# A change to a kernel

A Trainium2 kernel in raw Bass. Each change is traced through the code before it is run; then its result is given, and at the end why.

## The inputs

From the reference program:

~~~python
D_MODEL = 2048
BATCH = 1
SEQ = 512
DEPTH = 1
N_MIXERS = 3
D_INNER = D_MODEL
DIFF_HEADS = 8
DIFF_QK_DIM = D_INNER // (2 * DIFF_HEADS)
DIFF_V_DIM = 2 * DIFF_QK_DIM
MOBA_HEADS = 16
MOBA_HEAD_DIM = D_INNER // MOBA_HEADS
MOBA_BLOCK = 256
MOBA_TOPK = 3
MOBA_Q_CHUNK = 32
FOX_HEADS = 16
FOX_HEAD_DIM = D_INNER // FOX_HEADS
FORGET_W_SCALE = 0.1
FORGET_B_MIN = 2.0
FORGET_B_MAX = 5.0
REL_BUCKETS = 32
REL_MAX_DIST = 128
REL_HEADS = 16
Q_BLOCK = 128
LN_EPS = 1e-5
RMS_EPS = 1e-5
NEG = -1e30
DN_ALPHA = (2.0 * DEPTH) ** 0.25
DN_BETA = (8.0 * DEPTH) ** -0.25
kernel_name = "hybrid_diff_moba_fox_deepnorm"
~~~

The reference program's inputs, by name, type and shape:

~~~text
x: float32 [1, 512, 2048]
rel_bias: float32 [32, 16]
w_in_0: float32 [2048, 8192]
lam_q1_0: float32 [128]
lam_k1_0: float32 [128]
lam_q2_0: float32 [128]
lam_k2_0: float32 [128]
subln_g_0: float32 [256]
w_out_0: float32 [2048, 2048]
ln_g_0: float32 [2048]
ln_b_0: float32 [2048]
w_in_1: float32 [2048, 8192]
w_out_1: float32 [2048, 2048]
ln_g_1: float32 [2048]
ln_b_1: float32 [2048]
w_in_2: float32 [2048, 8208]
b_f_2: float32 [16]
w_out_2: float32 [2048, 2048]
ln_g_2: float32 [2048]
ln_b_2: float32 [2048]
w_in_3: float32 [2048, 8192]
lam_q1_3: float32 [128]
lam_k1_3: float32 [128]
lam_q2_3: float32 [128]
lam_k2_3: float32 [128]
subln_g_3: float32 [256]
w_out_3: float32 [2048, 2048]
ln_g_3: float32 [2048]
ln_b_3: float32 [2048]
~~~

## The kernel

This version passes the check below. Parts that the changes do not touch are left out, as marked.

~~~python
from contextlib import ExitStack
import math
import concourse.bass as bass
import numpy as np
from concourse import mybir
ALU = mybir.AluOpType
ACT = mybir.ActivationFunctionType
F32 = mybir.dt.float32
F32R = mybir.dt.float32r
P = 128
SEQ = 512
D = 2048
PAIRS = 8
PW = D // PAIRS
HD = PW // 2
ST = SEQ // P
XK = 2
KT = D // P
X_UNITS = [slice(0, 1), slice(1, 2), *(slice(k, k + XK) for k in range(2, KT, XK))]
QK = 4
QUARTERS = 4 * 4
VZ = 2 * 4
VK = KT // (QUARTERS - VZ)
QE = QK * PW
EARLY = 4
RING = 4
LEAD = RING - 1
B = 32
A_TILES = ST * (ST + 1) // 2
A_EARLY = A_TILES - ST
NC = 512
HC = NC // 2
CHUNKS = D // NC
OK = QE // NC
OQ = KT // OK
BUCKETS = 32
BIAS_W = 640
WARM = 8
SCALE = float(HD) ** -0.5
LAM_INIT = 0.8 - 0.6 * math.exp(-0.3 * 0)
ALPHA = 2.0 ** 0.25
EPS = 1e-5
MASKED = -1e30
LOWEST = -3.0e38
def diff_layer(nc, x, rel_bias, lam_q1, lam_k1, lam_q2, lam_k2, subln_g, ln_g, ln_b, x_cols, w_in_tiles,
               w_out_tiles, out):
    with ExitStack() as ctx:
        def sb(name, shape, dt=F32):
            return ctx.enter_context(nc.sbuf_tensor(name, shape, dt))
        def sem(name):
            return ctx.enter_context(nc.semaphore(name))
        xg_split = sb("xg_split", [P, 2, KT, SEQ], F32R)
        big = sb("big", [P, D * ST])
        r_rows = big[:].rearrange("p (s d) -> p s d", s=ST)
# ... lines 55 to 78 left out
        ln_g_all, ln_b_all = scratch[:, 0:D], scratch[:, D:2 * D]
        bias = sb("bias", [P, 2, SEQ])
        x_res = sb("x_res", [P, ST, NC])
        z_rows = x_res[:, 0:2].rearrange("p a (b e) -> p (a b) e", e=PW)
        ident = sb("ident", [P, P])
# ... lines 84 to 99 left out
        o_scale = sb("o_scale", [P, ST])
        stats = sb("stats", [P, ST, CHUNKS, 6])
        mean_var = sb("mean_var", [P, ST, 2])
        var_eps = sb("var_eps", [P, ST])
        r_std = sb("r_std", [P, ST])
        shift = sb("shift", [P, ST])
        line_dram = nc.dram_tensor("bias_lines", (16, BIAS_W), F32, kind="Internal")
        bias_dram = nc.dram_tensor("bias_by_distance", (16, P, BIAS_W), F32, kind="Internal")
        proj = ctx.enter_context(nc.psum_tensor("proj", [P, 4, 512], F32))
        att = ctx.enter_context(nc.psum_tensor("att", [P, 4, 512], F32))
        def score_tile(p, t):
            banks = proj if first_pair(p) else att
            if t == 0:
                return banks[:, 2].rearrange("p (h l s) -> p h l s", h=2, l=2)
            return banks[:, 3].rearrange("p (h s) -> p h s", h=2) if t == 1 else banks[:, 2 * t - 4:2 * t - 2]
        def first_pair(p):
            return isinstance(p, int) and p == 0
        def vz_banks(p):
            return att if first_pair(p) else proj
        av = att[:, 2:4].rearrange("p b (l e) -> p b l e", l=2)
        g_banks, b_banks = proj, att
        diag, neg_ident = bias[:, 0, 0:P], bias[:, 1, 0:P]
        offset_banks = [att[:, 1, 0:HC], att[:, 2, 0:HC], proj[:, 1, 0:HC], proj[:, 2, 0:HC], proj[:, 3, 0:HC]]
        def bank_cols(banks, cols):
            return banks[:, cols.start // NC:cols.stop // NC].rearrange("p b n -> p (b n)")
        x_loaded = [sem(f"x_loaded{i}") for i in range(len(X_UNITS))]
        raw_loaded = [sem(f"raw_loaded{i}") for i in range(RING)]
        small_loaded = sem("small_loaded")
        sub_loaded = sem("sub_loaded")
        table_loaded = sem("table_loaded")
        line_stored = sem("line_stored")
# ... lines 131 to 133 left out
        ln_loaded = sem("ln_loaded")
        out_stored = sem("out_stored")
        first_x_hi = sem("first_x_hi")
        ident_zero = sem("ident_zero")
        ident_ready = sem("ident_ready")
        rows_weighted = sem("rows_weighted")
        last_weighted = sem("last_weighted")
        neg_ready = sem("neg_ready")
        diag_ready = sem("diag_ready")
        offsets_done = sem("offsets_done")
        half_ready = sem("half_ready")
        consts_ready = sem("consts_ready")
        bias_line_ready = sem("bias_line_ready")
        lam_step = sem("lam_step")
        sub_ready = sem("sub_ready")
        lam_sums = sem("lam_sums")
# ... lines 150 to 176 left out
        max_ready = sem("max_ready")
# ... lines 178 to 197 left out
        tile_done = sem("tile_done")
        r_ready = sem("r_ready")
        stats_ready = sem("stats_ready")
        mv_ready = sem("mv_ready")
        var_ready = sem("var_ready")
        r_std_ready = sem("r_std_ready")
        shift_ready = sem("shift_ready")
        act_normed = sem("act_normed")
        pool_scaled = sem("pool_scaled")
        pool_rows_ready = sem("pool_rows_ready")
        centred = sem("centred")
        ln_moved = sem("ln_moved")
        rows_ready = sem("rows_ready")
        TOTAL = PAIRS * QUARTERS
        def ring(n):
            return n % RING
        def chunk_part(p, j):
            if first_pair(p):
                return (j - QK) % 2, (j - QK) // 2 + 1
            return j // QK, j % QK
        def a_tiles(t):
            return slice(t * (t + 1) // 2, (t + 1) * (t + 2) // 2)
        def turned_a(t):
            return aT_late if t == ST - 1 else aT_early[:, a_tiles(t)]
        def x_unit_of(k):
            return next(i for i, tiles in enumerate(X_UNITS) if tiles.start <= k < tiles.stop)
        FIRST = [slice(0, PW), slice(PW, 2 * PW)]
        SECOND = slice(2 * PW, QE)
        def split_view(n_static, part):
            return w_split[:, ring(n_static), part]
        def out_split_view(n, part):
            return w_late[:, n - LAST, part] if LAST <= n < LAST + RING else split_view(n, part)
        def out_splits(c, i):
            n = TOTAL + c * OQ + i + LEAD
            if n < LAST:
                return [n]
            return {LAST: [LAST, LAST + 1, LAST + 2], LAST + 1: [LAST + 3, LAST + 4],
                    LAST + 2: [LAST + 5, LAST + 6], LAST + 3: [LAST + 7]}.get(n, [])
        def load_res(eng, c):
            eng.dma_start(x_res[:], x[0, :, c * NC:(c + 1) * NC].rearrange("(s p) d -> p s d", p=P)
                          ).then_inc(res_loaded, 16)
        block = ctx.enter_context(nc.Block())
        @block.sync
        def _(sp):
            def load_x(i):
                tiles = X_UNITS[i]
                sp.dma_start(x_raw[:, tiles], x_cols[:, tiles]).then_inc(x_loaded[i], 16)
            def load_in(p, j):
                if not (first_pair(p) and j < RING):
                    sp.wait_ge(w_ready, p * QUARTERS + (j - RING + 1))
                tile = p * QUARTERS + j
                sp.dma_start(w_raw[:, ring(j)], w_in_tiles[bass.ds(tile * P, P), :]
                             ).then_inc(raw_loaded[ring(j)], 16)
            def load_out(c, i):
                n = TOTAL + c * OQ + i
                tile = c * OQ + i
                sp.wait_ge(w_ready, n - RING + 1)
                sp.dma_start(w_raw[:, ring(n)], w_out_tiles[tile * P:(tile + 1) * P, :]
                             ).then_inc(raw_loaded[ring(n)], 16)
            load_x(0)
            sp.dma_start(w_raw[:, 0, 0:2 * PW], w_in_tiles[0:P, 0:2 * PW]).then_inc(first_loaded, 16)
            sp.dma_start(w_raw[:, 0, SECOND], w_in_tiles[0:P, SECOND]).then_inc(raw_loaded[0], 16)
            load_x(1)
            sp.dma_start(w_raw[:, 1, 0:2 * PW], w_in_tiles[P:2 * P, 0:2 * PW]).then_inc(third_loaded, 16)
            sp.dma_start(w_raw[:, 1, SECOND], w_in_tiles[P:2 * P, SECOND]).then_inc(raw_loaded[1], 16)
            load_x(2)
            load_in(0, 2)
            load_in(0, 3)
            load_x(3)
            load_x(4)
            load_in(0, 4)
            load_x(5)
            load_x(6)
            sp.dma_start(table[:], rel_bias.rearrange("b h -> h b"),
                         allow_slow_non_contiguous=True).then_inc(table_loaded, 16)
            for i, vec in enumerate((lam_q1, lam_q2, lam_k1, lam_k2)):
                sp.dma_start(lam_vecs[:, i], vec.unsqueeze(0).to_broadcast([P, HD])).then_inc(small_loaded, 16)
            for e in range(2):
                sp.dma_start(sub_raw[:, e:e + 1], subln_g[e * P:(e + 1) * P].unsqueeze(1)).then_inc(sub_loaded, 16)
            for j in range(5, QUARTERS):
                load_in(0, j)
                if j == 5:
                    load_x(7)
                    load_x(8)
            with sp.Fori(1, PAIRS) as p:
                for j in range(QUARTERS):
                    load_in(p, j)
            for c in range(CHUNKS):
                for i in range(OQ):
                    load_out(c, i)
                if c == 1:
                    sp.wait_ge(g_ready, PAIRS)
                    sp.dma_start(ln_g_all, ln_g.unsqueeze(0).to_broadcast([P, D])).then_inc(ln_loaded, 16)
                    sp.dma_start(ln_b_all, ln_b.unsqueeze(0).to_broadcast([P, D])).then_inc(ln_loaded, 16)
            for s in range(ST):
                for i, cols in enumerate(vector_stores(s)):
                    sp.wait_ge(rows_ready, len(VECTOR_PIECES) * s + i + 1)
                    sp.dma_start(out[0, s * P:(s + 1) * P, cols], r_rows[:, s, cols]).then_inc(out_stored, 16)
            sp.wait_ge(out_stored, 16 * (len(VECTOR_PIECES) + len(POOL_PIECES)) * ST)
        @block.gpsimd
        def _(pool):
            nc.gpsimd.memset(minus_half[:], -0.5).then_inc(consts_ready, 1)
            def spread_bias(p):
                heads = slice(2 * p, 2 * p + 2)
                pool.dma_start(bias_dram.ap()[heads].rearrange("h q w -> q h w"),
                               line_dram.ap()[heads].unsqueeze(0).to_broadcast([P, 2, BIAS_W])).then_inc(bias_spread, 16)
            nc.gpsimd.memset(bias_line[:, SEQ:BIAS_W], MASKED).then_inc(bias_line_ready, 1)
            pool.wait_ge(table_loaded, 16)
            for bucket, cols in BUCKET_RUNS:
                nc.gpsimd.tensor_copy(bias_line[:, cols],
                                      table[:, bucket:bucket + 1].to_broadcast([16, cols.stop - cols.start])
                                      ).then_inc(bias_line_ready, 1)
            pool.wait_ge(bias_line_ready, len(BUCKET_RUNS) + 1)
            pool.dma_start(line_dram.ap(), bias_line).then_inc(line_stored, 16)
            pool.wait_ge(line_stored, 16)
            spread_bias(0)
            pool.wait_ge(consts_ready, 1)
            nc.gpsimd.memset(ident[:], 0.0).then_inc(ident_zero, 1)
            pool.wait_ge(ident_zero, 1)
            nc.gpsimd.affine_select(out=ident[:], in_=ident[:], compare_op=ALU.not_equal, fill=1.0, base=0,
                                    pattern=[[-1, P]], channel_multiplier=1).then_inc(ident_ready, 1)
            for p in range(PAIRS):
                pool.wait_ge(bias_spread, 16 * (p + 1))
                if p:
                    pool.wait_ge(max_ready, 2 * ST * p)
                pool.dma_start(bias[:], bass.AP(bias_dram, 2 * p * P * BIAS_W + P - 1,
                                                [[BIAS_W - 1, P], [P * BIAS_W, 2], [1, SEQ]])).then_inc(bias_loaded, 16)
                if p + 1 < PAIRS:
                    spread_bias(p + 1)
                for t in range(ST):
                    n = ST * p + t + 1
                    pool.wait_ge(sq_ready, n)
                    nc.gpsimd.tensor_scalar(mean_sq[:, t:t + 1], sq_sum[:, t:t + 1], 1.0 / PW, EPS,
                                            ALU.mult, ALU.add).then_inc(mean_ready, 1)
                    pool.wait_ge(mean_ready, n)
                    nc.gpsimd.tensor_tensor(rms[:, t:t + 1], mean_sq[:, t:t + 1], minus_half[:],
                                            ALU.pow).then_inc(rms_ready, 1)
            for s in range(ST):
                pool.wait_ge(var_ready, s + 1)
                nc.gpsimd.tensor_tensor(r_std[:, s:s + 1], var_eps[:, s:s + 1], minus_half[:],
                                        ALU.pow).then_inc(r_std_ready, 1)
                if s == ST - 1:
                    part = r_rows[:, s, POOL_PIECES[0]]
                    pool.wait_ge(diag_ready, 1)
                    nc.gpsimd.tensor_tensor(part, part, ln_g_all[:, POOL_PIECES[0]], ALU.mult).then_inc(last_weighted, 1)
                for i, cols in enumerate(pool_pieces(s)):
                    part = r_rows[:, s, cols]
                    pool.wait_ge(act_normed, len(POOL_PIECES) * s + i + 1)
                    nc.gpsimd.tensor_tensor(part, part, ln_g_all[:, cols], ALU.mult).then_inc(pool_scaled, 1)
                    pool.wait_ge(pool_scaled, len(POOL_PIECES) * s + i + 1)
                    nc.gpsimd.tensor_tensor(part, part, ln_b_all[:, cols], ALU.add).then_inc(pool_rows_ready, 1)
        @block.scalar
        def _(act):
            def split_hi_at(p, j):
                a = j + LEAD
                act.wait_ge(raw_loaded[ring(a)], p * (16 * QUARTERS // RING) + 16 * (a // RING + 1))
                if not (first_pair(p) and j == 0):
                    act.wait_ge(quarter_done, p * QUARTERS + j)
                nc.scalar.activation(split_view(a, 0), w_raw[:, ring(a)], ACT.Copy).then_inc(w_hi, 1)
            def xT_split(i):
                act.wait_ge(x_loaded[i], 16)
                nc.scalar.activation(xg_split[:, 0, X_UNITS[i]], x_raw[:, X_UNITS[i]], ACT.Copy).then_inc(xT_hi, 1)
            def q_chunk(p):
                act.wait_ge(quarter_done, VZ + 1 if first_pair(p) else p * QUARTERS + QK)
                nc.scalar.activation(qT[:, 0], proj[:, 0:2], ACT.Copy, scale=SCALE).then_inc(q_hi, 1)
            def k_chunk(p):
                act.wait_ge(quarter_done, VZ + 2 if first_pair(p) else p * QUARTERS + VZ)
                for e in range(2):
                    nc.scalar.activation(kT[:, 0, e], proj[:, 2 + e], ACT.Copy).then_inc(k_hi, 1)
            def vz_tiles(p):
                for s in range(ST):
                    if s < ST - 1:
                        act.wait_ge(vz_done, p * (ST - 1) + s + 1)
                    else:
                        act.wait_ge(quarter_done, (p + 1) * QUARTERS)
                    src = vz_banks(p)[:, s]
                    nc.scalar.activation(silu_z[:, s], src[:, PW:2 * PW], ACT.Exp, scale=-1.0)
                    nc.scalar.activation(z_rows[:, s], src[:, PW:2 * PW], ACT.Copy)
                    nc.scalar.activation(v[:, 0, s], src[:, 0:PW], ACT.Copy).then_inc(vz_hi, 1)
            def exps(p, t):
                act.wait_ge(neg_max_ready, p * ST + t + 1)
                for h in range(2):
                    e = logits[:, h, 0:(t + 1) * P]
                    nc.scalar.activation(e, e, ACT.Exp, bias=neg_max[:, h:h + 1],
                                         accum_out=row_sum[:, h:h + 1]).then_inc(exp_ready, 1)
            def aT_split(p, t):
                if not (first_pair(p) and t < 2):
                    act.wait_ge(av_done, p * ST + t - 1)
                act.wait_ge(aT_done, 2 * p + (1 if t < ST - 1 else 2))
                nc.scalar.activation(aT[:, t % 2, 0, 0:(t + 1) * P], turned_a(t).rearrange("p n c -> p (n c)"),
                                     ACT.Copy).then_inc(aT_hi, 1)
            def copy_low(p, t):
                if t == 0:
                    act.wait_ge(aT_done, 2 * p + 2)
                act.wait_ge(av_done, p * ST + t + 1)
                nc.scalar.activation(gated[:, t], av[:, t % 2, 1], ACT.Copy).then_inc(low_copied, 1)
            def norm(p, t):
                act.wait_ge(o_ready, p * ST + t + 1)
                nc.scalar.activation(sq_junk[t % 2], gated[:, t], ACT.Square, scale=inv_sum[:, t, 0:1],
                                     accum_out=sq_sum[:, t:t + 1]).then_inc(sq_ready, 1)
            def g_copy(p):
                act.wait_ge(nT_done, p + 1)
                for e in range(2):
                    dst = g[:, bass.ds(p * 2 + e, 1)]
                    last = nc.scalar.activation(dst.rearrange("p k (t s) -> p (k t) s", t=ST), gT[:, :, e], ACT.Copy,
                                                scale=sub_g[:, e:e + 1])
                last.then_inc(g_ready, 1)
            def late_steps(p, j):
                tiles = AV_STEPS.get(j - 1, ())
                for t in tiles:
                    copy_low(p, t)
                if j == 1:
                    aT_split(p, 2)
                    aT_split(p, 3)
                for t in tiles:
                    norm(p, t)
                if j == 6:
                    g_copy(p)
# ... lines 416 to 429 left out
            def g_early_hi():
                act.wait_ge(g_ready, PAIRS - 1)
                act.wait_ge(scores_done, PAIRS * ST)
                for i in range(EARLY // 2):
                    nc.scalar.activation(g_early[:, 0, 2 * i:2 * i + 2], g[:, 2 * i:2 * i + 2],
                                         ACT.Copy).then_inc(g_hi, 1)
            def first_split(i):
                act.wait_ge(raw_loaded[i], 16)
                nc.scalar.activation(split_view(i, 0), w_raw[:, i], ACT.Copy).then_inc(w_hi, 1)
            def second_split(i):
                act.wait_ge(raw_loaded[i], 16)
                nc.scalar.activation(w_split[:, i, 0, SECOND], w_raw[:, i, SECOND], ACT.Copy).then_inc(w_hi, 1)
# ... lines 442 to 471 left out
            def g_split_hi(i):
                if i == OQ - 1:
                    act.wait_ge(g_ready, PAIRS)
                else:
                    act.wait_ge(g_ready, PAIRS - 1)
                act.wait_ge(quarter_done, TOTAL)
                nc.scalar.activation(xg_split[:, 0, 2 * i:2 * i + 2], g[:, 2 * i:2 * i + 2],
                                     ACT.Copy).then_inc(g_hi, 1)
            for c in range(CHUNKS):
                for i in range(OQ):
                    if c == 0 and i in G_STEPS:
                        g_split_hi(G_STEPS[i])
                    for n in out_splits(c, i):
# ... lines 485 to 487 left out
                        elif n >= LAST + RING:
                            act.wait_ge(quarter_done, n - LEAD - RING)
                        nc.scalar.activation(out_split_view(n, 0), w_raw[:, ring(n)], ACT.Copy).then_inc(w_hi, 1)
                    if c == 0:
                        late_steps(PAIRS - 1, i)
                    if i == OQ - 2:
                        if c == 0:
                            for n in G_REST:
                                g_split_hi(n)
                            act.wait_ge(silu_ready, PAIRS * ST)
                        else:
                            act.wait_ge(r_ready, ST * c)
                        load_res(act, c)
            act.wait_ge(ln_loaded, 32)
            act.wait_ge(r_ready, (CHUNKS - 1) * ST)
            for c in range(CHUNKS - 1):
                last = nc.scalar.activation(g_banks[:, c], ln_g_all[:, c * NC:(c + 1) * NC], ACT.Copy)
            last.then_inc(ln_moved, 1)
            for s in range(ST):
                if s == ST - 1:
                    act.wait_ge(r_ready, CHUNKS * ST - ST + 1)
                    nc.scalar.activation(b_banks[:, 0], ln_b_all[:, 0:NC], ACT.Copy).then_inc(ln_moved, 1)
                act.wait_ge(shift_ready, s + 1)
                for cols in pool_pieces(s):
                    part = r_rows[:, s, cols]
                    nc.scalar.activation(part, part, ACT.Identity, scale=r_std[:, s:s + 1],
                                         bias=shift[:, s:s + 1]).then_inc(act_normed, 1)
                for i, cols in enumerate(pool_pieces(s)):
                    act.wait_ge(pool_rows_ready, len(POOL_PIECES) * s + i + 1)
                    act.dma_start(out[0, s * P:(s + 1) * P, cols], r_rows[:, s, cols]).then_inc(out_stored, 16)
        @block.vector
        def _(dve):
            def split_lo_at(p, j):
                a = j + LEAD
                dve.wait_ge(w_hi, p * QUARTERS + a + 1)
                nc.vector.tensor_tensor(split_view(a, 1), w_raw[:, ring(a)],
                                        split_view(a, 0).bitcast(F32), ALU.subtract).then_inc(w_ready, 1)
            def xT_split(i):
                dve.wait_ge(xT_hi, i + 1)
                tiles = X_UNITS[i]
                nc.vector.tensor_tensor(xg_split[:, 1, tiles], x_raw[:, tiles], xg_split[:, 0, tiles].bitcast(F32),
                                        ALU.subtract).then_inc(xT_ready, 1)
            def q_chunk(p):
                dve.wait_ge(q_hi, p + 1)
                nc.vector.scalar_tensor_tensor(qT[:, 1], proj[:, 0:2], SCALE, qT[:, 0].bitcast(F32),
                                               ALU.mult, ALU.subtract).then_inc(q_moved, 1)
            def k_chunk(p):
                for e in range(2):
                    dve.wait_ge(k_hi, 2 * p + e + 1)
                    nc.vector.tensor_tensor(kT[:, 1, e], proj[:, 2 + e], kT[:, 0, e].bitcast(F32),
                                            ALU.subtract).then_inc(k_moved, 1)
            def vz_tiles(p):
                for s in range(ST):
                    dve.wait_ge(vz_hi, p * ST + s + 1)
                    nc.vector.tensor_tensor(v[:, 1, s], vz_banks(p)[:, s, 0:PW], v[:, 0, s].bitcast(F32),
                                            ALU.subtract).then_inc(first_v_moved if first_pair(p) else vz_moved, 1)
                turn_a_late(p)
            def silu(p, t):
                part = silu_z[:, t]
                dve.wait_ge(vz_hi, p * ST + t + 1)
                nc.vector.tensor_scalar(part, part, 1.0, None, ALU.add).then_inc(z_denom, 1)
                dve.wait_ge(z_denom, p * ST + t + 1)
                nc.vector.reciprocal(part, part).then_inc(z_inv, 1)
                dve.wait_ge(z_inv, p * ST + t + 1)
                nc.vector.tensor_tensor(part, part, z_rows[:, t], ALU.mult).then_inc(silu_ready, 1)
# ... lines 553 to 574 left out
            def combine(p, t):
                n = p * ST + t + 1
                dve.wait_ge(exp_ready, n * 2)
                nc.vector.reciprocal(inv_sum[:, t], row_sum[:]).then_inc(inv_ready, 1)
                dve.wait_ge(inv_ready, n)
                nc.vector.scalar_tensor_tensor(mix[:], row_sum[:, 0:1], neg_lam[:], inv_sum[:, t, 1:2],
                                               ALU.mult, ALU.mult).then_inc(mix_ready, 1)
                dve.wait_ge(mix_ready, n)
                cols = slice(0, (t + 1) * P)
                nc.vector.scalar_tensor_tensor(a_rows[:, a_tiles(t)].rearrange("p n c -> p (n c)"),
                                               logits[:, 1, cols], mix[:],
                                               logits[:, 0, cols], ALU.mult, ALU.add).then_inc(a_ready, 1)
            def turn(dst, src):
                for i in range(P // B):
                    for j in range(P // B):
                        last = nc.vector.transpose(dst[j * B:(j + 1) * B, ..., i * B:(i + 1) * B],
                                                   src[i * B:(i + 1) * B, ..., j * B:(j + 1) * B])
                return last
            def turn_a_early(p):
                dve.wait_ge(a_ready, p * ST + ST - 1)
                if not first_pair(p):
                    dve.wait_ge(aT_ready, p * ST)
                turn(aT_early, a_rows[:, 0:A_EARLY]).then_inc(aT_done, 1)
            def turn_a_late(p):
                dve.wait_ge(a_ready, p * ST + ST)
                turn(aT_late, a_rows[:, A_EARLY:A_TILES]).then_inc(aT_done, 1)
            def turn_gated(p):
                dve.wait_ge(gated_ready, p * ST + ST)
                turn(gT, gated_tiles).then_inc(nT_done, 1)
            def aT_split(p, t):
                dve.wait_ge(aT_hi, p * ST + t + 1)
                cols = slice(0, (t + 1) * P)
                nc.vector.tensor_tensor(aT[:, t % 2, 1, cols], turned_a(t).rearrange("p n c -> p (n c)"),
                                        aT[:, t % 2, 0, cols].bitcast(F32), ALU.subtract).then_inc(aT_ready, 1)
            def add_low(p, t):
                dve.wait_ge(low_copied, p * ST + t + 1)
                nc.vector.tensor_tensor(gated[:, t], av[:, t % 2, 0], gated[:, t], ALU.add).then_inc(o_ready, 1)
            def gate(p, t):
                n = p * ST + t + 1
                dve.wait_ge(rms_ready, n)
                nc.vector.tensor_tensor(o_scale[:, t:t + 1], rms[:, t:t + 1], inv_sum[:, t, 0:1],
                                        ALU.mult).then_inc(o_scale_ready, 1)
                dve.wait_ge(o_scale_ready, n)
                dve.wait_ge(silu_ready, n)
                nc.vector.scalar_tensor_tensor(gated[:, t], gated[:, t], o_scale[:, t:t + 1], silu_z[:, t],
                                               ALU.mult, ALU.mult).then_inc(gated_ready, 1)
# ... lines 621 to 659 left out
            def g_early_lo():
                for i in range(EARLY // 2):
                    dve.wait_ge(g_hi, i + 1)
                    nc.vector.tensor_tensor(g_early[:, 1, 2 * i:2 * i + 2], g[:, 2 * i:2 * i + 2],
                                            g_early[:, 0, 2 * i:2 * i + 2].bitcast(F32),
                                            ALU.subtract).then_inc(g_split, 1)
            def first_split(i):
                dve.wait_ge(w_hi, i + 1)
                nc.vector.tensor_tensor(split_view(i, 1), w_raw[:, i], split_view(i, 0).bitcast(F32),
                                        ALU.subtract).then_inc(w_ready, 1)
            def second_split(i):
                dve.wait_ge(w_hi, i + 1)
                nc.vector.tensor_tensor(w_split[:, i, 1, SECOND], w_raw[:, i, SECOND],
                                        w_split[:, i, 0, SECOND].bitcast(F32), ALU.subtract).then_inc(w_ready, 1)
# ... lines 674 to 723 left out
            def g_split_lo(i):
                dve.wait_ge(g_hi, EARLY // 2 + G_ORDER.index(i) + 1)
                tiles = slice(2 * i, 2 * i + 2)
                nc.vector.tensor_tensor(xg_split[:, 1, tiles], g[:, tiles], xg_split[:, 0, tiles].bitcast(F32),
                                        ALU.subtract).then_inc(g_split, 1)
            def out_banks(c):
                return proj if c % 2 == 0 else att
            def residual(c, s):
                dve.wait_ge(res_loaded, 16 * (c + 1))
                nc.vector.scalar_tensor_tensor(r_rows[:, s, c * NC:(c + 1) * NC], x_res[:, s], ALPHA,
                                               out_banks(c)[:, s], ALU.mult, ALU.add).then_inc(r_ready, 1)
                dve.wait_ge(r_ready, ST * c + s + 1)
                nc.vector.bn_stats(stats[:, s, c], r_rows[:, s, c * NC:(c + 1) * NC]).then_inc(stats_ready, 1)
            for c in range(CHUNKS):
                for i in range(OQ):
                    if c == 0 and i in G_STEPS:
                        g_split_lo(G_STEPS[i])
                    for n in out_splits(c, i):
                        dve.wait_ge(w_hi, n + 1)
                        nc.vector.tensor_tensor(out_split_view(n, 1), w_raw[:, ring(n)],
                                                out_split_view(n, 0).bitcast(F32),
                                                ALU.subtract).then_inc(w_ready, 1)
                    if c == 0:
                        late_steps(PAIRS - 1, i)
# ... lines 748 to 750 left out
                    elif 0 <= i - (c == 1) < ST:
                        if i == (c == 1):
                            dve.wait_ge(quarter_done, TOTAL + OQ * c + i)
                            if c == 1:
                                dve.wait_ge(g_split, len(G_ORDER) + EARLY // 2)
                        residual(c - 1, i - (c == 1))
            for s in range(ST):
                c = CHUNKS - 1
                if s == ST - 1:
                    dve.wait_ge(ident_ready, 1)
                    nc.vector.tensor_scalar(neg_ident, ident[:], -1.0, None, ALU.mult).then_inc(neg_ready, 1)
                    dve.wait_ge(stats_ready, ST * c)
                    part = r_rows[:, s, NC:c * NC]
                    nc.vector.tensor_tensor(part, part, bank_cols(g_banks, slice(NC, c * NC)), ALU.mult
                                            ).then_inc(rows_weighted, 1)
                dve.wait_ge(tile_done, s + 1)
                residual(c, s)
                dve.wait_ge(stats_ready, ST * c + s + 1)
                nc.vector.bn_aggr(mean_var[:, s], stats[:, s].rearrange("p c k -> p (c k)")).then_inc(mv_ready, 1)
                dve.wait_ge(mv_ready, s + 1)
                nc.vector.tensor_scalar(var_eps[:, s:s + 1], mean_var[:, s, 1:2], EPS, None, ALU.add
                                        ).then_inc(var_ready, 1)
                if s == 0:
                    dve.wait_ge(ln_loaded, 32)
                    dve.wait_ge(ln_moved, 1)
                if s == ST - 1:
                    dve.wait_ge(ln_moved, 2)
                for i, cols in enumerate(VECTOR_PIECES[:1] if s == ST - 1 else VECTOR_PIECES):
                    part = r_rows[:, s, cols]
                    nc.vector.scalar_tensor_tensor(part, part, mean_var[:, s, 0:1], bank_cols(g_banks, cols),
                                                   ALU.subtract, ALU.mult).then_inc(centred, 1)
                    if i == 0:
                        dve.wait_ge(r_std_ready, s + 1)
                        if s == ST - 1:
                            dve.wait_ge(neg_ready, 1)
                            nc.vector.tensor_scalar(diag, neg_ident, mean_var[:, s, 0:1], r_std[:, s:s + 1],
                                                    ALU.mult, ALU.mult).then_inc(diag_ready, 1)
                        nc.vector.scalar_tensor_tensor(shift[:, s:s + 1], mean_var[:, s, 0:1], -1.0,
                                                       r_std[:, s:s + 1], ALU.mult, ALU.mult
                                                       ).then_inc(shift_ready, 1)
                    dve.wait_ge(centred, len(VECTOR_PIECES) * s + i + 1)
                    nc.vector.scalar_tensor_tensor(part, part, r_std[:, s:s + 1],
                                                   bank_cols(b_banks, cols) if s == ST - 1 else ln_b_all[:, cols],
                                                   ALU.mult, ALU.add).then_inc(rows_ready, 1)
            dve.wait_ge(last_weighted, 1)
            for i, cols in enumerate(OFFSET_PIECES):
                part = r_rows[:, ST - 1, cols]
                dve.wait_ge(offsets_done, i + 1)
                nc.vector.scalar_tensor_tensor(part, part, r_std[:, ST - 1:ST], offset_banks[i], ALU.mult, ALU.add
                                               ).then_inc(half_ready if i in (0, 2) else rows_ready, 1)
        @block.tensor
        def _(pe):
            def mm(dst, lhsT, rhs, start, stop):
                return nc.tensor.matmul(dst, lhsT, rhs, start=start, stop=stop, skip_group_check=True)
            def mixed_unit(k):
                x_hi, x_lo = xg_split[:, 0, k], xg_split[:, 1, k]
# ... lines 807 to 921 left out
            def late_inserts(p, j):
                if j in AV_STEPS:
                    weigh_v(p, AV_STEPS[j])
            def own_inserts(p, j):
                t = j - (10 if first_pair(p) else 9)
                if t in (0, 2):
                    scores_of(p, t)
                    scores_of(p, t + 1)
# ... lines 930 to 948 left out
            def out_product(c, i, s, w_hi_part, w_lo_part, first, final):
                dst = (proj if c % 2 == 0 else att)[:, s]
                for kk in range(OK):
                    k = i * OK + kk
                    rows = slice(s * P, (s + 1) * P)
                    src = g_early if c < 2 and k < EARLY else xg_split
                    g_hi_part, g_lo_part = src[:, 0, k, rows], src[:, 1, k, rows]
                    wh = w_hi_part.rearrange("p (k n) -> p k n", k=OK)[:, kk]
                    wl = w_lo_part.rearrange("p (k n) -> p k n", k=OK)[:, kk]
                    mm(dst, g_hi_part, wh, first and kk == 0, False)
                    mm(dst, g_hi_part, wl, False, False)
                    last = mm(dst, g_lo_part, wh, False, final and kk == OK - 1)
                return last
            for step, (c, i) in enumerate(OUT_ORDER[:(CHUNKS - 1) * OQ]):
# ... lines 963 to 966 left out
                elif c == 1 and i == 0:
                    pe.wait_ge(o_ready, PAIRS * ST)
                elif i == 0:
                    pe.wait_ge(g_split, len(G_ORDER) + EARLY // 2)
                    pe.wait_ge(r_ready, ST)
                for s in range(ST):
                    if c == 0 and i == 0:
                        pe.wait_ge(vz_moved, (PAIRS - 1) * ST + s + 1)
                    last = out_product(c, i, s, split_view(n, 0), split_view(n, 1), i == 0, i == OQ - 1)
                last.then_inc(quarter_done, 1)
                if c == 0:
                    late_inserts(PAIRS - 1, i)
            pe.wait_ge(r_ready, 2 * ST)
            for s in range(ST):
                for i in range(OQ):
                    n = LAST + i
                    if s == 0:
                        pe.wait_ge(w_ready, n + 1)
                    last = out_product(CHUNKS - 1, i, s, out_split_view(n, 0), out_split_view(n, 1),
                                       i == 0, i == OQ - 1)
                last.then_inc(tile_done, 1)
            pe.wait_ge(ln_loaded, 32)
            pe.wait_ge(ident_ready, 1)
            pe.wait_ge(rows_weighted, 1)
            for bank, cols in zip(offset_banks, OFFSET_PIECES):
                mm(bank, ident[:], ln_b_all[:, cols], True, False)
            pe.wait_ge(diag_ready, 1)
            for bank, cols in zip(offset_banks, OFFSET_PIECES):
                mm(bank, diag, ln_g_all[:, cols], False, True).then_inc(offsets_done, 1)
AV_STEPS = {0: (0, 1), 3: (2, 3)}
LAST = PAIRS * QUARTERS + (CHUNKS - 1) * OQ
OUT_ORDER = [(c, i) for c in range(CHUNKS) for i in range(OQ)]
OUT_ORDER[OQ - 1], OUT_ORDER[OQ] = OUT_ORDER[OQ], OUT_ORDER[OQ - 1]
G_STEPS = {i: i + 2 for i in range(OQ - 3)}
G_REST = [OQ - 1, 0, 1]
G_ORDER = [*G_STEPS.values(), *G_REST]
VECTOR_PIECES = [slice(c * NC, (c + 1) * NC) for c in range(CHUNKS - 1)]
OFFSET_PIECES = [slice(i * HC, (i + 1) * HC) for i in range(2, 7)]
def vector_stores(s):
    return [*VECTOR_PIECES, OFFSET_PIECES[-1]] if s == ST - 1 else VECTOR_PIECES
def pool_pieces(s):
    return POOL_PIECES[1:] if s == ST - 1 else POOL_PIECES
POOL_PIECES = [slice(6 * D // 8, 7 * D // 8), slice(7 * D // 8, D)]
def _bucket_runs():
    dist = SEQ - 1 - np.arange(SEQ)
    n = np.maximum(dist, 1).astype(np.float32)
    exact = BUCKETS // 2
    large = exact + (np.log(n / np.float32(exact)) / np.float32(math.log(128 / exact))
                     * np.float32(BUCKETS - exact)).astype(np.int32)
    bucket = np.where(dist < exact, dist, np.minimum(large, BUCKETS - 1)).tolist()
    edges = [0, *(i for i in range(1, SEQ) if bucket[i] != bucket[i - 1]), SEQ]
    return [(bucket[a], slice(a, b)) for a, b in zip(edges, edges[1:])]
BUCKET_RUNS = _bucket_runs()
_INS = ["x", "rel_bias", "lam_q1_0", "lam_k1_0", "lam_q2_0", "lam_k2_0", "subln_g_0", "ln_g_0", "ln_b_0"]
def kernel(**inputs):
# ... lines 1022 to 1027 left out
    for name in _INS:
        a = _np.ascontiguousarray(inputs[name])
        arrays[f"in_{name}_dram"] = a
        args.append(nc.dram_tensor(f"in_{name}_dram", a.shape, _mybir.dt.from_np(a.dtype), kind="ExternalInput").ap())
    cols = _np.ascontiguousarray(inputs["x"][0].reshape(SEQ, KT, P).transpose(2, 1, 0))
    arrays["x_cols_dram"] = cols
    args.append(nc.dram_tensor("x_cols_dram", cols.shape, _mybir.dt.from_np(cols.dtype), kind="ExternalInput").ap())
# ... lines 1035 to 1042 left out
    for name, tiles in (("w_in_tiles", w_in), ("w_out_tiles", w_out)):
        a = _np.ascontiguousarray(tiles).reshape(-1, QE)
        arrays[f"{name}_dram"] = a
        args.append(nc.dram_tensor(f"{name}_dram", a.shape, _mybir.dt.from_np(a.dtype), kind="ExternalInput").ap())
    args.append(nc.dram_tensor("out_dram", (1, SEQ, D), _mybir.dt.float32, kind="ExternalOutput").ap())
# ... lines 1048 to 1051 left out
~~~

## The check

Each version is built for the chip and then run in the instruction-level simulator with its race detector on. The run must end, and the outputs must be finite and agree with the reference within bounds. A version can fail by a data race, a semaphore race, a deadlock, NaN or inf, wrong values, a read of memory that it has not written, or a refusal by the build. The simulator fills memory that was never written with NaN and refuses most reads of bytes that still belong to an earlier tile.

## Change 1, to the kernel above

~~~diff
--- before.py
+++ after.py
@@ -103,6 +103,7 @@
         var_eps = sb("var_eps", [P, ST])
         r_std = sb("r_std", [P, ST])
         shift = sb("shift", [P, ST])
+        neg_mean = sb("neg_mean", [P, 1])
         line_dram = nc.dram_tensor("bias_lines", (16, BIAS_W), F32, kind="Internal")
         bias_dram = nc.dram_tensor("bias_by_distance", (16, P, BIAS_W), F32, kind="Internal")
         proj = ctx.enter_context(nc.psum_tensor("proj", [P, 4, 512], F32))
@@ -117,11 +118,12 @@
         def vz_banks(p):
             return att if first_pair(p) else proj
         av = att[:, 2:4].rearrange("p b (l e) -> p b l e", l=2)
-        g_banks, b_banks = proj, att
-        diag, neg_ident = bias[:, 0, 0:P], bias[:, 1, 0:P]
-        offset_banks = [att[:, 1, 0:HC], att[:, 2, 0:HC], proj[:, 1, 0:HC], proj[:, 2, 0:HC], proj[:, 3, 0:HC]]
+        g_banks, b_bank = proj, att[:, 0]
+        last_bank = att[:, ST - 1]
+        x_last = bias[:, 0]
+        diag, neg_ident = bias[:, 1, 0:P], bias[:, 1, P:2 * P]
         def bank_cols(banks, cols):
-            return banks[:, cols.start // NC:cols.stop // NC].rearrange("p b n -> p (b n)")
+            return banks[:].rearrange("p b n -> p (b n)")[:, cols]
         x_loaded = [sem(f"x_loaded{i}") for i in range(len(X_UNITS))]
         raw_loaded = [sem(f"raw_loaded{i}") for i in range(RING)]
         small_loaded = sem("small_loaded")
@@ -137,10 +139,12 @@
         ident_zero = sem("ident_zero")
         ident_ready = sem("ident_ready")
         rows_weighted = sem("rows_weighted")
-        last_weighted = sem("last_weighted")
         neg_ready = sem("neg_ready")
         diag_ready = sem("diag_ready")
-        offsets_done = sem("offsets_done")
+        last_x_loaded = sem("last_x_loaded")
+        last_seeded = sem("last_seeded")
+        neg_mean_ready = sem("neg_mean_ready")
+        mean_taken = sem("mean_taken")
         half_ready = sem("half_ready")
         consts_ready = sem("consts_ready")
         bias_line_ready = sem("bias_line_ready")
@@ -337,15 +341,20 @@
                 nc.gpsimd.tensor_tensor(r_std[:, s:s + 1], var_eps[:, s:s + 1], minus_half[:],
                                         ALU.pow).then_inc(r_std_ready, 1)
                 if s == ST - 1:
-                    part = r_rows[:, s, POOL_PIECES[0]]
-                    pool.wait_ge(diag_ready, 1)
-                    nc.gpsimd.tensor_tensor(part, part, ln_g_all[:, POOL_PIECES[0]], ALU.mult).then_inc(last_weighted, 1)
-                for i, cols in enumerate(pool_pieces(s)):
-                    part = r_rows[:, s, cols]
-                    pool.wait_ge(act_normed, len(POOL_PIECES) * s + i + 1)
-                    nc.gpsimd.tensor_tensor(part, part, ln_g_all[:, cols], ALU.mult).then_inc(pool_scaled, 1)
-                    pool.wait_ge(pool_scaled, len(POOL_PIECES) * s + i + 1)
-                    nc.gpsimd.tensor_tensor(part, part, ln_b_all[:, cols], ALU.add).then_inc(pool_rows_ready, 1)
+                    first, second = (r_rows[:, s, cols] for cols in LAST_POOL)
+                    pool.wait_ge(act_normed, len(POOL_PIECES) * s + 1)
+                    nc.gpsimd.tensor_tensor(second, second, ln_g_all[:, LAST_POOL[1]], ALU.mult).then_inc(pool_scaled, 1)
+                    pool.wait_ge(act_normed, len(POOL_PIECES) * s + 2)
+                    nc.gpsimd.tensor_tensor(first, first, ln_b_all[:, LAST_POOL[0]], ALU.add).then_inc(pool_rows_ready, 1)
+                    pool.wait_ge(act_normed, len(POOL_PIECES) * s + 3)
+                    nc.gpsimd.tensor_tensor(second, second, ln_b_all[:, LAST_POOL[1]], ALU.add).then_inc(pool_rows_ready, 1)
+                else:
+                    for i, cols in enumerate(POOL_PIECES):
+                        part = r_rows[:, s, cols]
+                        pool.wait_ge(act_normed, len(POOL_PIECES) * s + i + 1)
+                        nc.gpsimd.tensor_tensor(part, part, ln_g_all[:, cols], ALU.mult).then_inc(pool_scaled, 1)
+                        pool.wait_ge(pool_scaled, len(POOL_PIECES) * s + i + 1)
+                        nc.gpsimd.tensor_tensor(part, part, ln_b_all[:, cols], ALU.add).then_inc(pool_rows_ready, 1)
         @block.scalar
         def _(act):
             def split_hi_at(p, j):
@@ -498,23 +507,45 @@
                         else:
                             act.wait_ge(r_ready, ST * c)
                         load_res(act, c)
+                        if c == 1:
+                            act.wait_ge(max_ready, 2 * ST * PAIRS)
+                            act.dma_start(x_last, x[0, (ST - 1) * P:ST * P, (CHUNKS - 1) * NC:D]).then_inc(last_x_loaded, 16)
+                        elif c == 2:
+                            act.wait_ge(last_x_loaded, 16)
+                            nc.scalar.activation(last_bank, x_last, ACT.Copy, scale=ALPHA).then_inc(last_seeded, 1)
             act.wait_ge(ln_loaded, 32)
             act.wait_ge(r_ready, (CHUNKS - 1) * ST)
             for c in range(CHUNKS - 1):
                 last = nc.scalar.activation(g_banks[:, c], ln_g_all[:, c * NC:(c + 1) * NC], ACT.Copy)
             last.then_inc(ln_moved, 1)
-            for s in range(ST):
-                if s == ST - 1:
-                    act.wait_ge(r_ready, CHUNKS * ST - ST + 1)
-                    nc.scalar.activation(b_banks[:, 0], ln_b_all[:, 0:NC], ACT.Copy).then_inc(ln_moved, 1)
+            for s in range(ST - 1):
                 act.wait_ge(shift_ready, s + 1)
-                for cols in pool_pieces(s):
+                for cols in POOL_PIECES:
                     part = r_rows[:, s, cols]
                     nc.scalar.activation(part, part, ACT.Identity, scale=r_std[:, s:s + 1],
                                          bias=shift[:, s:s + 1]).then_inc(act_normed, 1)
-                for i, cols in enumerate(pool_pieces(s)):
+                for i, cols in enumerate(POOL_PIECES):
                     act.wait_ge(pool_rows_ready, len(POOL_PIECES) * s + i + 1)
                     act.dma_start(out[0, s * P:(s + 1) * P, cols], r_rows[:, s, cols]).then_inc(out_stored, 16)
+            s = ST - 1
+            act.wait_ge(r_ready, CHUNKS * ST - ST + 1)
+            nc.scalar.activation(b_bank, ln_b_all[:, LAST_COLS], ACT.Copy).then_inc(ln_moved, 1)
+            act.wait_ge(neg_ready, 1)
+            act.wait_ge(mv_ready, ST)
+            nc.scalar.activation(diag, neg_ident, ACT.Copy, scale=mean_var[:, s, 0:1]).then_inc(diag_ready, 1)
+            nc.scalar.activation(neg_mean[:], mean_var[:, s, 0:1], ACT.Copy, scale=-1.0).then_inc(neg_mean_ready, 1)
+            first, second = (r_rows[:, s, cols] for cols in LAST_POOL)
+            act.wait_ge(neg_mean_ready, 1)
+            nc.scalar.activation(second, second, ACT.Identity, bias=neg_mean[:]).then_inc(act_normed, 1)
+            act.wait_ge(mean_taken, 1)
+            act.wait_ge(r_std_ready, ST)
+            nc.scalar.activation(first, bank_cols(g_banks, LAST_POOL[0]), ACT.Copy, scale=r_std[:, s:s + 1]
+                                 ).then_inc(act_normed, 1)
+            act.wait_ge(pool_scaled, len(POOL_PIECES) * s + 1)
+            nc.scalar.activation(second, second, ACT.Copy, scale=r_std[:, s:s + 1]).then_inc(act_normed, 1)
+            for i, cols in enumerate(LAST_POOL):
+                act.wait_ge(pool_rows_ready, len(POOL_PIECES) * s + i + 1)
+                act.dma_start(out[0, s * P:(s + 1) * P, cols], r_rows[:, s, cols]).then_inc(out_stored, 16)
         @block.vector
         def _(dve):
             def split_lo_at(p, j):
@@ -754,50 +785,54 @@
                             if c == 1:
                                 dve.wait_ge(g_split, len(G_ORDER) + EARLY // 2)
                         residual(c - 1, i - (c == 1))
-            for s in range(ST):
-                c = CHUNKS - 1
-                if s == ST - 1:
-                    dve.wait_ge(ident_ready, 1)
-                    nc.vector.tensor_scalar(neg_ident, ident[:], -1.0, None, ALU.mult).then_inc(neg_ready, 1)
-                    dve.wait_ge(stats_ready, ST * c)
-                    part = r_rows[:, s, NC:c * NC]
-                    nc.vector.tensor_tensor(part, part, bank_cols(g_banks, slice(NC, c * NC)), ALU.mult
-                                            ).then_inc(rows_weighted, 1)
-                dve.wait_ge(tile_done, s + 1)
-                residual(c, s)
-                dve.wait_ge(stats_ready, ST * c + s + 1)
+            def row_stats(s):
+                dve.wait_ge(stats_ready, ST * (CHUNKS - 1) + s + 1)
                 nc.vector.bn_aggr(mean_var[:, s], stats[:, s].rearrange("p c k -> p (c k)")).then_inc(mv_ready, 1)
                 dve.wait_ge(mv_ready, s + 1)
                 nc.vector.tensor_scalar(var_eps[:, s:s + 1], mean_var[:, s, 1:2], EPS, None, ALU.add
                                         ).then_inc(var_ready, 1)
+            for s in range(ST - 1):
+                dve.wait_ge(tile_done, s + 1)
+                residual(CHUNKS - 1, s)
+                row_stats(s)
                 if s == 0:
                     dve.wait_ge(ln_loaded, 32)
                     dve.wait_ge(ln_moved, 1)
-                if s == ST - 1:
-                    dve.wait_ge(ln_moved, 2)
-                for i, cols in enumerate(VECTOR_PIECES[:1] if s == ST - 1 else VECTOR_PIECES):
+                for i, cols in enumerate(VECTOR_PIECES):
                     part = r_rows[:, s, cols]
                     nc.vector.scalar_tensor_tensor(part, part, mean_var[:, s, 0:1], bank_cols(g_banks, cols),
                                                    ALU.subtract, ALU.mult).then_inc(centred, 1)
                     if i == 0:
                         dve.wait_ge(r_std_ready, s + 1)
-                        if s == ST - 1:
-                            dve.wait_ge(neg_ready, 1)
-                            nc.vector.tensor_scalar(diag, neg_ident, mean_var[:, s, 0:1], r_std[:, s:s + 1],
-                                                    ALU.mult, ALU.mult).then_inc(diag_ready, 1)
                         nc.vector.scalar_tensor_tensor(shift[:, s:s + 1], mean_var[:, s, 0:1], -1.0,
                                                        r_std[:, s:s + 1], ALU.mult, ALU.mult
                                                        ).then_inc(shift_ready, 1)
                     dve.wait_ge(centred, len(VECTOR_PIECES) * s + i + 1)
-                    nc.vector.scalar_tensor_tensor(part, part, r_std[:, s:s + 1],
-                                                   bank_cols(b_banks, cols) if s == ST - 1 else ln_b_all[:, cols],
+                    nc.vector.scalar_tensor_tensor(part, part, r_std[:, s:s + 1], ln_b_all[:, cols],
                                                    ALU.mult, ALU.add).then_inc(rows_ready, 1)
-            dve.wait_ge(last_weighted, 1)
-            for i, cols in enumerate(OFFSET_PIECES):
-                part = r_rows[:, ST - 1, cols]
-                dve.wait_ge(offsets_done, i + 1)
-                nc.vector.scalar_tensor_tensor(part, part, r_std[:, ST - 1:ST], offset_banks[i], ALU.mult, ALU.add
-                                               ).then_inc(half_ready if i in (0, 2) else rows_ready, 1)
+            s = ST - 1
+            dve.wait_ge(ident_ready, 1)
+            dve.wait_ge(last_seeded, 1)
+            nc.vector.tensor_scalar(neg_ident, ident[:], -1.0, None, ALU.mult).then_inc(neg_ready, 1)
+            dve.wait_ge(stats_ready, ST * (CHUNKS - 1))
+            seeds = slice(0, LAST_POOL[0].stop)
+            nc.vector.tensor_tensor(bank_cols(g_banks, seeds), r_rows[:, s, seeds], bank_cols(g_banks, seeds), ALU.mult
+                                    ).then_inc(rows_weighted, 1)
+            dve.wait_ge(tile_done, ST)
+            nc.vector.bn_stats(stats[:, s, CHUNKS - 1], last_bank).then_inc(stats_ready, 1)
+            row_stats(s)
+            part = r_rows[:, s, LAST_COLS]
+            nc.vector.scalar_tensor_tensor(part, last_bank, mean_var[:, s, 0:1], ln_g_all[:, LAST_COLS],
+                                           ALU.subtract, ALU.mult).then_inc(centred, 1)
+            dve.wait_ge(r_std_ready, ST)
+            dve.wait_ge(ln_moved, 2)
+            dve.wait_ge(centred, len(VECTOR_PIECES) * s + 1)
+            nc.vector.scalar_tensor_tensor(part, part, r_std[:, s:s + 1], b_bank, ALU.mult, ALU.add).then_inc(rows_ready, 1)
+            for i, cols in enumerate(LAST_VECTOR):
+                dve.wait_ge(mean_taken, i + 2)
+                nc.vector.scalar_tensor_tensor(r_rows[:, s, cols], bank_cols(g_banks, cols), r_std[:, s:s + 1],
+                                               ln_b_all[:, cols], ALU.mult, ALU.add
+                                               ).then_inc(rows_ready if i % 2 else half_ready, 1)
         @block.tensor
         def _(pe):
             def mm(dst, lhsT, rhs, start, stop):
@@ -978,21 +1013,20 @@
                     late_inserts(PAIRS - 1, i)
             pe.wait_ge(r_ready, 2 * ST)
             for s in range(ST):
+                if s == ST - 1:
+                    pe.wait_ge(last_seeded, 1)
                 for i in range(OQ):
                     n = LAST + i
                     if s == 0:
                         pe.wait_ge(w_ready, n + 1)
                     last = out_product(CHUNKS - 1, i, s, out_split_view(n, 0), out_split_view(n, 1),
-                                       i == 0, i == OQ - 1)
+                                       i == 0 and s < ST - 1, i == OQ - 1)
                 last.then_inc(tile_done, 1)
             pe.wait_ge(ln_loaded, 32)
-            pe.wait_ge(ident_ready, 1)
             pe.wait_ge(rows_weighted, 1)
-            for bank, cols in zip(offset_banks, OFFSET_PIECES):
-                mm(bank, ident[:], ln_b_all[:, cols], True, False)
             pe.wait_ge(diag_ready, 1)
-            for bank, cols in zip(offset_banks, OFFSET_PIECES):
-                mm(bank, diag, ln_g_all[:, cols], False, True).then_inc(offsets_done, 1)
+            for cols in (LAST_POOL[0], *LAST_VECTOR):
+                mm(bank_cols(g_banks, cols), diag, ln_g_all[:, cols], False, True).then_inc(mean_taken, 1)
 AV_STEPS = {0: (0, 1), 3: (2, 3)}
 LAST = PAIRS * QUARTERS + (CHUNKS - 1) * OQ
 OUT_ORDER = [(c, i) for c in range(CHUNKS) for i in range(OQ)]
@@ -1001,12 +1035,12 @@
 G_REST = [OQ - 1, 0, 1]
 G_ORDER = [*G_STEPS.values(), *G_REST]
 VECTOR_PIECES = [slice(c * NC, (c + 1) * NC) for c in range(CHUNKS - 1)]
-OFFSET_PIECES = [slice(i * HC, (i + 1) * HC) for i in range(2, 7)]
+POOL_PIECES = [slice(6 * D // 8, 7 * D // 8), slice(7 * D // 8, D)]
+LAST_COLS = slice(D - NC, D)
+LAST_VECTOR = [slice(i * HC, (i + 1) * HC) for i in range(4)]
+LAST_POOL = [slice(4 * HC, 5 * HC), slice(5 * HC, 6 * HC)]
 def vector_stores(s):
-    return [*VECTOR_PIECES, OFFSET_PIECES[-1]] if s == ST - 1 else VECTOR_PIECES
-def pool_pieces(s):
-    return POOL_PIECES[1:] if s == ST - 1 else POOL_PIECES
-POOL_PIECES = [slice(6 * D // 8, 7 * D // 8), slice(7 * D // 8, D)]
+    return [LAST_COLS, VECTOR_PIECES[0], VECTOR_PIECES[1]] if s == ST - 1 else VECTOR_PIECES
 def _bucket_runs():
     dist = SEQ - 1 - np.arange(SEQ)
     n = np.maximum(dist, 1).astype(np.float32)
~~~

### Trace

1. Hunks in order. Constants: ST=4, CHUNKS=4, OK=2, OQ=8, HC=256.
- Adds SBUF `neg_mean` [128,1].
- `b_bank`=att bank 0, `last_bank`=att bank 3, `x_last`=`bias[:,0]`, `diag`=`bias[:,1,0:128]`, `neg_ident`=`bias[:,1,128:256]`. `offset_banks` goes; `bank_cols` slices any columns.
- Semaphores: `last_weighted`, `offsets_done` go; `last_x_loaded`, `last_seeded`, `neg_mean_ready`, `mean_taken` come.
- Pool: tile 3 works on `LAST_POOL` (1024:1280, 1280:1536).
- ACT: loads `x_last` (c=1), seeds `last_bank` (c=2), gets a new tail for tile 3.
- DVE: `row_stats`; tile 3 weights proj in place and reads `last_bank`.
- PE: tile 3 of chunk 3 has no `start`; five matmuls into proj.
- Lists: `LAST_COLS`=1536:2048, `LAST_VECTOR`=four pieces of 0:1024, `vector_stores(3)`.

2. Does the `x_last` DMA overwrite bias still in use? It follows `act.wait_ge(max_ready, 2 * ST * PAIRS)`=64. Pool's reload waits 8·p for p pairs, so 64 covers eight pairs. The incrementing lines in `logits_of` are left out. Source [128,512] matches `bias[:,0]`. The reader waits `last_x_loaded` 16, a semaphore with one DMA. `neg_ident` is written after `last_seeded` and `diag` later on ACT, so both follow the wait for 64, on bytes disjoint from `x_last`.

3. Is att bank 3 free for the seed? At c=2, i=6, ACT has passed `act.wait_ge(r_ready, ST * c)`=8. Increments 5..8 are `residual(1, 0..3)`, the last readers of chunk 1 in att. PE is then in chunk 2 (proj) or chunk 3 tiles 0..2 (att banks 0..2). Bank 3 is entered only after `pe.wait_ge(last_seeded, 1)`.

4. Does tile 3 add to the seed or overwrite it? The Trainium skill, PSUM — Partial Sum Buffer, states that ScalarE and VectorE writes leave the written bits alone, and that a matmul without `first_mm` adds where the bit is set. Chunk 1's `out_product` wrote all 512 columns and 128 partitions of att bank 3. The starts of chunk 3, tiles 0..2, clear only banks 0..2. `i == 0 and s < ST - 1` is false at s=3, so the bank ends as ALPHA·x plus the product, which is what `residual` formed.

5. The in-place weighting of proj columns 0:1280. Earlier DVE reads of `g_banks` each end in `dve.wait_ge(centred, ...)`, reaching 9 after s=2. `ln_moved` 1 was waited at s=0. `r_rows[:,3,0:1280]` is covered by `stats_ready` 12. The instruction has one PSUM input and an fp32 PSUM output, both legal. Bits in proj banks 0..2 stay set from chunk 2. The matmuls with `diag` = −mean on the diagonal therefore give r·g − mean·g. They follow `rows_weighted` 1 and `diag_ready` 1.

6. Statistics for tile 3. `stats_ready` is 12 after chunk 2 and 13..15 after s=0..2. `bn_stats(..., last_bank)` after `tile_done` 4 gives 16, and `row_stats(3)` waits 12+3+1=16. `mv_ready` and `var_ready` reach 4. `centred` becomes 10 against a wait of 3·3+1=10. `b_bank` is written after `r_ready` 13, which is `residual(3,0)` reading att bank 0, and it is read after `ln_moved` 2. `r_ready` now ends at 15, and no printed wait asks for 16.

7. ACT and Pool on tile 3. `act_normed`, `pool_scaled` and `pool_rows_ready` all stand at 6.
- ACT writes `neg_mean`, waits `neg_mean_ready`, centres `second` (7). `mv_ready` 4 places this after the DVE's last use of those bytes.
- Pool waits 7 and multiplies by g (`pool_scaled` 7).
- ACT waits `mean_taken` 1 and `r_std_ready` 4, reads proj bank 2, writes `first` (8). `mean_taken` 1 follows `rows_weighted`, so the DVE read of `first` is finished.
- ACT waits `pool_scaled` 7 and scales `second` (9).
- Pool adds b after 8 and after 9, giving `pool_rows_ready` 7 and 8, which the two stores wait on.
Pool computes `r_std[:,3]` before its first `act_normed` wait, so no cycle forms. Pool touches SBUF only.

8. The final matmuls against their readers, by bank.
- mm1: 1024:1280, proj bank 2, `mean_taken` 1
- mm2: 0:256, bank 0, value 2
- mm3: 256:512, bank 0, value 3
- mm4: 512:768, bank 1, value 4
- mm5: 768:1024, bank 1, value 5

DVE runs `dve.wait_ge(mean_taken, i + 2)`. At i=0 it waits 2 and reads bank 0, columns 0:256. At i=1 it waits 3. At i=2 it waits 4 and reads bank 1, columns 512:768. At i=3 it waits 5. Each read follows the matmul on its own columns. ACT's bank 2 read meets no other engine, since mm2..mm5 and the DVE use banks 0 and 1.

9. Is the read at i=0 ordered against mm3, which writes the same bank? Value 2 is posted by mm2, and mm3 is the next PE instruction with no wait before it. The DVE's last waits ahead of the loop are `r_std_ready` 4 (Pool, from `var_ready`), `ln_moved` 2 (ACT, issued before `diag`) and `centred` 10 (its own). None descends from mm3, and PE waits on nothing the DVE does here. Both accesses span all 128 partitions. The Trainium skill, PSUM — Partial Sum Buffer, states that a TensorE write and a VectorE read on one bank × quadrant collide even on disjoint columns, and that guarding must go by bank. The removed `offset_banks` gave each of the five pieces its own bank, so `offsets_done` i+1 sufficed there. Here i=0 is unordered against mm3 in bank 0, and i=2 against mm5 in bank 1: a bank conflict.

10. Stores. `rows_ready` is 9 after s=2, 10 after `LAST_COLS`, 11 at i=1 and 12 at i=3. SP waits 10, 11, 12 for 1536:2048, 0:512 and 512:1024. The halves from i=0 and i=2 post only `half_ready`, which no printed line waits on. Their order before the store rests on VectorE completing in order. The Trainium skill calls that queue strict FIFO but does not state completion order, so this stays open; it lies after step 9 in any case. SP issues 12 stores and ACT 6+2, so 20·16=320 equals `16 * (3 + 2) * 4`, and all 2048 columns of tile 3 are stored.

11. Removed waits. PE's `ident_ready` wait goes with its use of `ident`; the DVE keeps its own. `last_weighted` guarded 1536:1792, now written by the DVE alone. SBUF growth is one [128,1] tensor.

12. Weighing. Counts balance, no deadlock appears, both seeded accumulations find their bits set, and the arithmetic matches the layer norm. The first fault met is step 9: nothing orders the DVE's read of proj bank 0 at i=0 against mm3, and the same holds for bank 1 at i=2. The missing order exists on every schedule, while an actual overlap depends on timing, since the DVE may arrive after all five matmuls end. The expected result is a data race, reported as a PSUM bank conflict.

Verdict before the run: it fails with a data race (chance of passing: 24 in 100).

### Result

The version failed with a data race.

~~~text
PsumBankConflict: PSUM bank conflict (core 0): DVE READ(proj) and the earlier PE WRITE(proj) both use PSUM bank 0, partitions 0-31, and nothing orders them: the earlier instruction is PE instruction #4187 and engine DVE is only synchronized with PE instructions through #4186.
Prior Instruction I-4064 :  PE Matmult out=[dt.float32@proj_set+256:[[2048, 128], [1, 256]]] in=[dt.float32@scratch_set+256:[[4096, 128], [1, 256]], dt.float32@bias_set+512:[[1024, 128], [1, 128]]] start_tensor_calc=False stop_tensor_calc=True tile_size=(128, 128) tile_position=(0, 0)  update:S[mean_taken]++1
Current Instruction I-2225 : DVE TensorScalarPtr wait:S[mean_taken]>=2 out=[dt.float32@big_set+6144:[[8192, 128], [1, 256]]] in=[dt.float32@proj_set:[[2048, 128], [1, 256]], dt.float32@r_std_set+3:[[4, 128], [1, 1]], dt.float32@scratch_set+2048:[[4096, 128], [1, 256]]] op0=AluOpType.mult reverse0=False op1=AluOpType.add reverse1=False apply_transpose=False is_tensor_scalar_addr=False is_scalar_tensor_tensor=True is_tensor_tensor_scan=False negate_second_output=False  update:S[half_ready]++1
~~~

## Trying a fix

Step 9 found this fault. PE #4187, writing `proj_set+256`, is mm3; `wait:S[mean_taken]>=2` is the DVE at i=0, synchronized only through #4186, mm2. Bank 1 has the same slip at i=2. Each wait must count its bank's last matmul: 3, 3, 5, 5.

~~~diff
--- before.py
+++ after.py
@@ -830,5 +830,5 @@
             nc.vector.scalar_tensor_tensor(part, part, r_std[:, s:s + 1], b_bank, ALU.mult, ALU.add).then_inc(rows_ready, 1)
             for i, cols in enumerate(LAST_VECTOR):
-                dve.wait_ge(mean_taken, i + 2)
+                dve.wait_ge(mean_taken, 2 * (i // 2) + 3)
                 nc.vector.scalar_tensor_tensor(r_rows[:, s, cols], bank_cols(g_banks, cols), r_std[:, s:s + 1],
                                                ln_b_all[:, cols], ALU.mult, ALU.add
~~~

Values 3 and 5 follow the last write to banks 0 and 1, so both DVE pairs start after their bank is finished. PE posts five increments and waits on nothing from this loop, so no cycle forms. ACT's bank 2 read already follows that bank's only final matmul. No space or count changes. The remaining risk is a fault the stop hid, in the seeded accumulation, left-out `max_ready` lines or stores; the trace's counts make that unlikely. Chance of passing: 90 in 100.

The patched version passed the check.

The run confirms that waits of 3, 3, 5, 5 close the reported conflict and its twin in bank 1; nothing ran on a chip. The patch cures the fault. It gives up starting the DVE at i=0 beside mm3 and at i=2 beside mm5. Giving the pieces separate banks would be another place to mend.

## Why change 1 failed

The deciding rule is the one that step 9 cites: two engines on one bank × quadrant collide even on disjoint columns, so guarding goes by bank. Before the change, `offset_banks` gave each of the five pieces its own bank, so `offsets_done` i+1 was enough.

On a chip, harm comes whenever the two accesses overlap: the skill page reports a collision error and wrong read data.

The trace in hindsight. Steps 8 and 9 decided it, and both hold: the bank table of step 8 gives step 9 its pair. Step 2 rested on left-out lines for the increments of `max_ready`. The bank 1 conflict at i=2 was never reported, since the run stopped earlier, and the patched version does not have it. The doubt of step 10 (halves posting only `half_ready`) stands unchanged in the patched version, so the simulator accepts it; this settles nothing about the chip. The caveat of step 12 on timing did not matter to the checker, which objects to the missing order itself.

To carry over. When matmul outputs narrower than a PSUM bank are packed side by side and each is released by its own semaphore count, map every piece to its bank and check each access by another engine against the later matmuls into the same bank and quadrants, not only the matmul on its own columns.
